# A change to a kernel

A Trainium2 kernel in Tile. Each change is traced through the code before it is run; then its result is given, and at the end why.

## The inputs

From the reference program:

~~~python
D_MODEL = 1024
BATCH = 1
SEQ = 1024
DEPTH = 1
SSD_HEADS = 16
SSD_HEAD_DIM = 64
SSD_WIDTH = SSD_HEADS * SSD_HEAD_DIM
SSD_GROUPS = 2
SSD_STATE = 128
CONV_WIDTH = 4
CHUNK = 128
CONV_CH = SSD_WIDTH + 2 * SSD_GROUPS * SSD_STATE
ATT_HEADS = 16
ATT_HEAD_DIM = 64
ATT_WIDTH = ATT_HEADS * ATT_HEAD_DIM
Q_BLOCK = 128
MIX_WIDTH = SSD_WIDTH + ATT_WIDTH
IN_SIZES = (SSD_WIDTH, CONV_CH, SSD_HEADS, ATT_WIDTH, ATT_WIDTH, ATT_WIDTH, ATT_HEADS)
IN_WIDTH = sum(IN_SIZES)
D_FF = 4 * D_MODEL
EPS = 1e-5
kernel_name = "hymba_ssd_fox_sqrelu_block"
_first_inputs = setup_inputs
_narrow_inputs = setup_inputs
~~~

The reference program's inputs, by name, type and shape:

~~~text
x: float32 [1, 1024, 1024]
norm_mix_w: float32 [1, 1024]
w_in: float32 [1, 1024, 5664]
conv_w: float32 [1, 4, 1536]
conv_b: float32 [1, 1536]
dt_bias: float32 [1, 16]
a_log: float32 [1, 16]
d_skip: float32 [1, 16]
ssd_norm_w: float32 [1, 1024]
f_bias: float32 [1, 16]
w_out: float32 [1, 2048, 1024]
norm_mlp_w: float32 [1, 1024]
w_up: float32 [1, 1024, 4096]
w_down: float32 [1, 4096, 1024]
norm_final_w: float32 [1024]
~~~

## The kernel

This version passes the check below. Parts that the changes do not touch are left out, as marked.

~~~python
from collections import deque
from contextlib import ExitStack
import concourse.bass as bass
import concourse.tile as tile
from concourse import mybir
from concourse._compat import with_exitstack
from concourse.masks import make_identity
F32 = mybir.dt.float32
F32R = mybir.dt.float32r
BF16 = mybir.dt.bfloat16
AF = mybir.ActivationFunctionType
ALU = mybir.AluOpType
AX = mybir.AxisListType
P = 128
T = 1024
D = 1024
NK = D // P
NT = T // P
SSD_W = 1024
NH = 16
HD = 64
GW = 512
GH = 8
COL_Z = 0
COL_X = 1024
COL_B = 2048
COL_C = 2304
COL_DT = 2560
COL_Q = 2576
COL_K = 3600
COL_V = 4624
COL_F = 5648
FF = 4096
NF = FF // P
EPS = 1e-5
NEG = -1e30
FLOOR = -3e38
STAG = 5
VLAG = 4
# ... lines 40 to 59 left out
):
# ... lines 61 to 67 left out
    kept = set()
    class Ordered:
        def __init__(self, engine, key):
            self.engine, self.key = engine, key
        def __getattr__(self, op):
            call = getattr(self.engine, op)
            def run(*args, **kw):
                i = call(*args, **kw)
                if self.key in kept:
                    tc.keep_in_program_order(i)
                return i
            return run
    ve, ac, gp, te, sy = (
        Ordered(e, k)
        for e, k in ((nc.vector, "v"), (nc.scalar, "a"), (nc.gpsimd, "g"), (nc.tensor, "t"), (nc.sync, "s"))
    )
    cp = ctx.enter_context(tc.tile_pool(name="cp", bufs=1))
    mp = ctx.enter_context(tc.tile_pool(name="mp", bufs=1))
    sp = ctx.enter_context(tc.tile_pool(name="sp", bufs=2))
    dp = ctx.enter_context(tc.tile_pool(name="dp", bufs=1, space=bass.MemoryType.DRAM))
    pp = ctx.enter_context(tc.tile_pool(name="pp", bufs=1, space=bass.MemoryType.PSUM))
    BUFS = {"hT": 16, "ws": 2, "w": 6, "q": 12, "v": 4, "p": 4, "p0": 4, "t": 6, "y": 2, "vt": 1}
    PBUFS = {"d": 2, "s": 3, "t": 2, "v": 1}
    def sb(tag, shape, dt, name):
        return mp.tile(shape, dt, name=name, tag=tag, bufs=BUFS[tag])
    def small(shape, tag, name, bufs=4):
        return sp.tile(shape, F32, name=name, tag=tag, bufs=bufs)
    def ps(tag, name):
        return pp.tile([P, 512], F32, name=name, tag=tag, bufs=PBUFS[tag])
    def r32(ap):
        return ap.bitcast(F32)
    xts = []
    def xload(tt):
        xt = sb("q", [P, D], F32, f"x{tt}")
        sy.dma_start(out=xt, in_=xin[tt * P:(tt + 1) * P, :])
        xts.append(xt)
# ... lines 104 to 106 left out
    sy.dma_start(out=mraw, in_=norm_mix_w.rearrange("o (c p) -> (o c) p", p=P))
    ident = cp.tile([P, P], F32, name="ident")
# ... lines 109 to 116 left out
    causal = cp.tile([P, 512], BF16, name="causal")
    ve.memset(causal[:, 0:384], 0.0)
    ve.tensor_copy(causal[:, 384:512], maskf)
    warm = cp.tile([P, 1], F32, name="warm")
    ve.memset(warm, 0.0)
    ac.activation(warm, warm, AF.Exp)
    prm = cp.tile([P, 84], F32, name="prm")
# ... lines 124 to 126 left out
    def conv_wt(j, ct):
        return prm[:, j * 12 + ct:j * 12 + ct + 1]
    def conv_bs(ct):
        return prm[:, 48 + ct:49 + ct]
    def mixw(k):
        return prm[:, 76 + k:77 + k]
    def ssdw(k):
        return prm[:, 60 + k:61 + k]
    def mlpw(k):
        return prm[:, 68 + k:69 + k]
    mhalf = cp.tile([P, 1], F32, name="mhalf")
    ve.memset(mhalf, -0.5)
    def rstd_of(ss, n, name, eps=EPS):
        v = small([P, 1], "rs_v", f"v_{name}")
        gp.tensor_scalar(out=v, in0=ss, scalar1=1.0 / n, scalar2=eps, op0=ALU.mult, op1=ALU.add)
        gp.tensor_tensor(out=v, in0=v, in1=mhalf, op=ALU.pow)
        return v
    def wload(src, name):
        ws = sb("ws", [P, NK, P], F32, f"ws_{name}")
        if not isinstance(src, (list, tuple)):
            src = [(src, 0, P)]
        for s, a, b in src:
            sy.dma_start(out=ws[:, :, a:b], in_=s)
        return ws
    def wsplit(ws, name, th="w", tl="w"):
        wh = sb(th, list(ws.shape), F32R, f"wh_{name}")
        wl = sb(tl, list(ws.shape), F32R, f"wl_{name}")
        m = ws.shape[1] // 2
        for ix in ((slice(None), slice(0, m)), (slice(None), slice(m, 2 * m))):
            gp.tensor_scalar(out=wh[ix], in0=ws[ix], scalar1=1.0, scalar2=1.0, op0=ALU.mult, op1=ALU.mult)
            ve.tensor_tensor(out=wl[ix], in0=ws[ix], in1=r32(wh[ix]), op=ALU.subtract)
        return wh, wl
    def wcols(w, c0, n=P):
        return w[:, c0:c0 + n].rearrange("(k p) c -> p k c", p=P)
# ... lines 161 to 173 left out
    hh = [sb("hT", [P, T], F32R, f"hh{k}") for k in range(NK)]
    hl = [sb("hT", [P, T], F32R, f"hl{k}") for k in range(NK)]
    junk = sb("p", [P, D], F32, "xsq")
    def xscale(tt, by):
        xt = xts[tt]
        ss = small([P, 1], "ss1", f"ss_x{tt}")
        ac.activation(junk, xt, AF.Square, accum_out=ss)
        rs = rstd_of(ss, D, f"x{tt}")
        by.tensor_scalar(out=xt, in0=xt, scalar1=rs, scalar2=1.0, op0=ALU.mult, op1=ALU.mult)
    def xturn(pr, k2):
        pt = ps(("s", "t")[k2 % 2], f"nt_x_{pr}_{k2}")
        for kk in range(2):
# ... lines 186 to 189 left out
        parts = []
# ... lines 191 to 196 left out
        for k, src, dh in parts:
# ... lines 198 to 201 left out
    v_t = sb("p0", [P, NT, 32], F32, "g_v")
    def gates():
        g3 = [P, NT, 32]
        def row(ap):
            return ap.unsqueeze(1).to_broadcast(g3)
        e_t = sb("p0", g3, F32, "g_e")
        ve.scalar_tensor_tensor(out=e_t, in0=v_t, scalar=-1.0, in1=v_t, op0=ALU.mult, op1=ALU.max)
        ac.activation(e_t, e_t, AF.Exp, scale=-1.0)
        s_t = sb("p0", g3, F32, "g_s")
        ve.tensor_scalar_add(s_t, e_t, 2.0)
        ve.reciprocal(s_t, s_t)
        ve.tensor_tensor(out=s_t, in0=s_t, in1=e_t, op=ALU.mult)
        s2_t = sb("p0", g3, F32, "g_s2")
        ve.tensor_tensor(out=s2_t, in0=s_t, in1=s_t, op=ALU.mult)
# ... lines 216 to 221 left out
        ve.scalar_tensor_tensor(out=l_t, in0=l_t, scalar=2.0, in1=s_t, op0=ALU.add, op1=ALU.mult)
        ve.scalar_tensor_tensor(out=s_t, in0=v_t, scalar=0.0, in1=l_t, op0=ALU.max, op1=ALU.add)
# ... lines 224 to 227 left out
        ve.tensor_tensor(out=v_t, in0=s_t, in1=row(hdec), op=ALU.mult)
        sp_t = cp.tile([P, NT, NH], F32, name="g_sp")
# ... lines 230 to 237 left out
    yT_d = dp.tile([2 * SSD_W, T], F32, name="yT_d")
    def mm(out, lhsT, rhs, start=True, stop=True):
        te.matmul(out, lhsT, rhs, start=start, stop=stop)
    def tr(out, in_, idn):
        te.transpose(out, in_, idn)
# ... lines 243 to 248 left out
    def push(prep, body):
        queue.append([list(prep) if prep else [], body])
    def after(n, fn):
        later.append([tick[0] + n, fn])
    def run_later(until):
        due = sorted((x for x in later if x[0] <= until), key=lambda x: x[0])
        later[:] = [x for x in later if x[0] > until]
        for _, fn in due:
            fn()
    def ahead():
        for job in list(queue)[:look[0]]:
            if job[0]:
                job[0].pop(0)()
                return
    def fill(n):
        while n > 0:
            if cur[0] is None:
                if not queue:
                    run_later(1 << 60)
                    return
                job = queue.popleft()
                while job[0]:
                    job[0].pop(0)()
                cur[0] = job[1]()
            try:
                next(cur[0])
                n -= 1
                tick[0] += 1
                run_later(tick[0])
                if tick[0] % every[0] == 0:
                    ahead()
            except StopIteration:
                cur[0] = None
    def drain():
        fill(1 << 30)
    def proj_mm(wh, wl, name, done):
        for th in range(2):
            pd = ps("d", f"pj_{name}_{th}")
            n = 0
            for k in range(NK):
                for a, b in ((wh, hh), (wh, hl), (wl, hh)):
                    mm(pd, a[:, k, :], b[k][:, th * 512:(th + 1) * 512], n == 0, n == 3 * NK - 1)
                    n += 1
                    if n < 3 * NK:
                        yield
            done(th, pd)
            yield
    low = [ve]
    def split_pieces(load, name, w, tag="w", tail=None):
        st = {}
        def first():
            st["s"] = load()
        def half(hf):
            src = st["s"]
            n = src.shape[-1]
# ... lines 304 to 325 left out
    def prep_cols(src, name, w):
        return split_pieces(lambda: wload(src, name), name, w)
    def xbc_job(ct, name, res):
        w = []
        def body():
            raw = sb("p", [P, T], F32, f"raw_{name}")
            def done(th, pd):
                ac.copy(raw[:, th * 512:(th + 1) * 512], pd)
# ... lines 334 to 338 left out
            def tap(s):
                ve.scalar_tensor_tensor(
                    out=acc[:, s:], in0=raw[:, :T - s], scalar=conv_wt(3 - s, ct), in1=acc[:, s:],
                    op0=ALU.mult, op1=ALU.add,
                )
            def last():
                o = sb("q", [P, T], F32, f"xbc_{name}")
                ac.activation(raw, acc, AF.Tanh)
                ve.scalar_tensor_tensor(out=o, in0=raw, scalar=1.0, in1=acc, op0=ALU.add, op1=ALU.mult)
                res[name[:-1] if name[0] != "x" else name[2:]] = o
# ... lines 349 to 379 left out
    def xbc_jobs(g):
        res = {}
        xbc_job(8 + g, f"b{g}", res)
        xbc_job(10 + g, f"c{g}", res)
        xbc_job(4 * g, f"x{g}0", res)
        bc_job(g, res)
        for i in range(1, 4):
            xbc_job(4 * g + i, f"x{g}{i}", res)
        return res
    gw = sb("t", [P, NK, 32], F32, "gw")
    def z_weights(g, cb, nm0, w, gate=False):
# ... lines 391 to 393 left out
        for k0 in range(0, NK, nk):
            m = min(nk, NK - k0)
            nm = f"z{g}_{cb}_{nm0}_{k0}"
            rows = win[k0 * P:(k0 + m) * P]
            def load(rows=rows, nm=nm, m=m):
                ws = sb("p" if gate else "ws", [P, m, 256], F32, f"ws{nm}")
                sy.dma_start(out=ws, in_=wcols(rows, c0, 256))
                return ws
            prep += split_pieces(load, nm, w, "q" if gate and k0 else "w", gw[:, k0:k0 + m, :] if gate else None)
        return prep
    def z_job(g, cb, tts, z, w=None, gate=False):
        prep = None
        nk = 3 if gate else 4
# ... lines 407 to 435 left out
    def hb3(ap):
        return ap.unsqueeze(2).to_broadcast([P, GH, HD])
    def ssd_scan(g, res, z, nfill, pre):
# ... lines 439 to 441 left out
        eb, xd, py_in = {}, {}, {}
        def decay(c, step=0):
            e = sb("p", [P, GH, P], F32, f"eb{g}_{c}")
            sy.dma_start(out=e, in_=cum_d[h0:h0 + GH, c * P:(c + 1) * P].partition_broadcast(P))
            eb[c] = e
            def heads(i0, i1):
                for h in range(i0, i1):
                    cs = tq["cum"][:, c, h0 + h:h0 + h + 1]
                    ac.activation(e[:, h, :], e[:, h, :], AF.Relu, scale=-1.0, bias=cs)
            def expo():
                ac.activation(e, e, AF.Exp, scale=-1.0)
            def times():
                ve.tensor_tensor(
                    out=e, in0=e, in1=cbm[:, c, :].unsqueeze(1).to_broadcast([P, GH, P]), op=ALU.mult
                )
# ... lines 457 to 478 left out
        def put(c):
            yf = py_in.pop(c)
            py = ps("v", f"py{g}_{c}")
            for i in range(4):
                tr(py[:, i * P:(i + 1) * P], yf[:, i * P:(i + 1) * P], ident)
            yt = sb("p0", [P, 4, P], F32, f"yt{g}_{c}")
            ac.copy(yt.rearrange("p i t -> p (i t)"), py)
            sy.dma_start(
                out=yT_d[g * GW:(g + 1) * GW, c * P:(c + 1) * P].rearrange("(i p) t -> p i t", p=P), in_=yt
            )
# ... lines 489 to 519 left out
                t2 = sb("p0", [P, GH, HD], F32, f"yo{nm}")
# ... lines 521 to 531 left out
            yf = sb("p0", [P, GW], F32, f"y{nm}")
# ... lines 533 to 545 left out
    def qk_job(h):
# ... lines 547 to 561 left out
                def dup(o, i):
                    gp.tensor_scalar(
                        out=o, in0=r32(i), scalar1=1.0, scalar2=1.0, op0=ALU.mult, op1=ALU.mult
                    )
                def kpart():
                    ac.copy(k1[64:128, s], pd[64:128])
                    ve.tensor_tensor(
                        out=k2[0:64, s], in0=pd[64:128], in1=r32(k1[64:128, s]), op=ALU.subtract
                    )
# ... lines 571 to 581 left out
        )
    def v_job(pr):
        w = []
        def body():
            v2 = [sb("v", [P, NT, P], F32R, f"v{pr}_{a}") for a in range(2)]
            vts = []
            def done(hf, pd):
                vt = sb("vt", [P, 512], F32, f"vt{pr}_{hf}")
                ac.copy(vt, pd)
                vts.append(vt)
# ... lines 592 to 596 left out
                def split(a):
                    src = p3[:, :, a * HD:(a + 1) * HD]
                    dh = v2[a][:, hf * 4:hf * 4 + 4, 0:HD]
                    dl = v2[a][:, hf * 4:hf * 4 + 4, HD:P]
                    ac.copy(dh, src)
                    ve.tensor_tensor(out=dl, in0=src, in1=r32(dh), op=ALU.subtract)
# ... lines 603 to 617 left out
        nm = f"{h}_{i}"
# ... lines 619 to 626 left out
        last = b == nb - 1
# ... lines 628 to 665 left out
    def tp_step(h, g, j):
        i0 = max(0, j - 4 * g)
        w0 = i0 * P
        tp = ps("t", f"tp{h}_{g}_{j}")
        for ii in range(i0, 4):
            tr(tp[:, ii * P:(ii + 1) * P], scores[h, 4 * g + ii][:, j * P:(j + 1) * P], ident)
        ph = sb("t", [P, 512], F32R, f"ph{h}_{g}_{j}")
        pl = sb("t", [P, 512], F32R, f"pl{h}_{g}_{j}")
        ac.copy(ph[:, w0:], tp[:, w0:])
        ve.tensor_tensor(out=pl[:, w0:], in0=tp[:, w0:], in1=r32(ph[:, w0:]), op=ALU.subtract)
        turned[h, g, j] = ph, pl, w0
# ... lines 677 to 693 left out
    def s_cost(h, i, b):
        w = min((i + 1) * P - b * 512, 512)
        return 2 * max(w, 256)
    EG = 4
    h1 = {}
    def oproj_jobs(eg, row=None):
        w = []
        prep = []
        for e in range(EG):
            ee = eg * EG + e
            def load(ee=ee):
                ws = sb("ws", [P, D], F32, f"wso{ee}")
                sy.dma_start(out=ws, in_=wout[ee * P:(ee + 1) * P, :])
                return ws
# ... lines 708 to 710 left out
        def yload(th, e):
            ee = eg * EG + e
            yr[th, e] = sb("ws", [P, 512], F32, f"yr{ee}_{th}")
            sy.dma_start(out=yr[th, e], in_=yT_d[ee * P:(ee + 1) * P, th * 512:(th + 1) * 512])
# ... lines 715 to 737 left out
        def ytag(th, e):
            if eg == 0:
                return "hT"
            if eg < EG - 1 or th == 0:
                return "vp"[th]
            return "t" if e < 3 else "y"
# ... lines 744 to 786 left out
    sy.dma_start(out=gw[:, :, 0:16], in_=wcols(win, COL_DT, 16))
    sy.dma_start(out=gw[:, :, 16:32], in_=wcols(win, COL_F, 16))
    xload(4)
    xload(5)
    dskip = cp.tile([P, NH], F32, name="dskip")
    sy.dma_start(out=dskip, in_=d_skip[0].partition_broadcast(P))
    hbias = cp.tile([P, 32], F32, name="hbias")
    sy.dma_start(out=hbias[:, 0:16], in_=dt_bias[0].partition_broadcast(P))
    sy.dma_start(out=hbias[:, 16:32], in_=f_bias[0].partition_broadcast(P))
    xload(6)
    xload(7)
    hsgn = cp.tile([P, 32], F32, name="hsgn")
    ve.memset(hsgn[:, 0:16], 1.0)
    ve.memset(hsgn[:, 16:32], -1.0)
    hdec = cp.tile([P, 32], F32, name="hdec")
    ve.memset(hdec[:, 16:32], -1.0)
    sy.dma_start(out=hdec[:, 0:16], in_=a_log[0].partition_broadcast(P))
    praw = sb("t", [76, P], F32, "praw")
    sy.dma_start(out=praw[0:48], in_=conv_w.rearrange("o j (c p) -> (o j c) p", p=P))
    sy.dma_start(out=praw[48:60], in_=conv_b.rearrange("o (c p) -> (o c) p", p=P))
    sy.dma_start(out=praw[60:68], in_=ssd_norm_w.rearrange("o (c p) -> (o c) p", p=P))
    sy.dma_start(out=praw[68:76], in_=norm_mlp_w.rearrange("o (c p) -> (o c) p", p=P))
# ... lines 809 to 823 left out
    for pr in range(4):
# ... lines 825 to 860 left out
    cum_d = dp.tile([16, T], F32, name="cum_d")
    sy.dma_start(out=cum_d, in_=cum_t[0:16])
    cq_d = dp.tile([16, 4, T], F32, name="cq_d")
    ck_d = dp.tile([16, 4, T], F32, name="ck_d")
# ... lines 865 to 867 left out
    ve.tensor_tensor(out=c2, in0=c_t, in1=r32(c1), op=ALU.subtract)
    onr = sb("q", [32, T], F32R, "g_onr")
    ve.tensor_scalar(out=onr, in0=c_t, scalar1=0.0, scalar2=1.0, op0=ALU.mult, op1=ALU.add)
    sy.dma_start(out=cq_d[:, 0, :], in_=r32(c1[16:32]))
    sy.dma_start(out=cq_d[:, 1, :], in_=r32(onr[16:32]))
    sy.dma_start(out=cq_d[:, 2, :], in_=r32(c2[16:32]))
    sy.dma_start(out=cq_d[:, 3, :], in_=r32(onr[16:32]))
# ... lines 875 to 878 left out
    sy.dma_start(out=ck_d[:, 0, :], in_=r32(onr[16:32]))
    sy.dma_start(out=ck_d[:, 1, :], in_=r32(n1[16:32]))
    sy.dma_start(out=ck_d[:, 2, :], in_=r32(onr[16:32]))
    sy.dma_start(out=ck_d[:, 3, :], in_=r32(n2[16:32]))
    ce_d = dp.tile([16, NT], F32, name="ce_d")
# ... lines 884 to 886 left out
    cdb = cp.tile([P, NH, NT], F32, name="cdb")
# ... lines 888 to 895 left out
    for nm in ("cum", "ecum", "dec"):
        tq[nm] = cp.tile([P, NT, NH], F32, name=f"tq_{nm}")
# ... lines 898 to 946 left out
    def width(h, g, j):
        return 512 - P * max(0, j - 4 * g)
    own = {}
    for n, st in enumerate(steps):
# ... lines 951 to 955 left out
        own[st] = c
    target = sum(own[st] for st in steps if st[0] == 3) / 12 + 3072
    debt = 0.0
    tp_step(*steps[0])
    for n, st in enumerate(steps):
        h, g, j = st
        if g == 0 and j == 0:
            if h + 2 < NH:
# ... lines 964 to 969 left out
        if n + 1 < len(steps):
            tp_step(*steps[n + 1])
        debt += max(0.0, target - own[st])
        units = plan.get(st, ())
        total = int(debt / 512)
        debt -= 512 * total
        seq = [("s", u) for u in units]
        if j == 4 * g + 3:
            seq = [("v", st)] + seq + [None]
        else:
            seq = seq + [("v", st)]
        parts = len(seq)
        for k, unit in enumerate(seq):
            fill(total * (k + 1) // parts - total * k // parts)
            if unit is not None:
                (s_bank if unit[0] == "s" else pv_step)(*unit[1])
    kept.discard("t")
    drain()
    for eg in range(1, EG - 1):
        oproj_jobs(eg)
    h1_d = dp.tile([T, D], F32, name="h1_d")
    HK = NK // 2
    gq = {m: [None] * HK for m in ("b11", "b21", "b22", "t1", "t2", "t3", "t4")}
    nts, sq_ss = {}, {}
    def gtile(m, k):
        o = sb("hT" if m in ("b11", "b21", "t1", "t2") else "q", [P, 2, 512], F32R, f"g_{m}_{k}")
        gq[m][k] = o
        return o
    def parts(o, src, low_by):
        ac.copy(o[:, 0], src)
        low_by.tensor_tensor(out=o[:, 1], in0=src, in1=r32(o[:, 0]), op=ALU.subtract)
    def norm_row(tt, dh):
        if tt < NT - 1 and dh == 0:
            return
        if tt not in nts:
            nts[tt] = sb("ws" if tt in (4, 5) else "p", [P, D], F32, f"hn{tt}")
            sq_ss[tt] = small([P, 2], "ss3", f"ss_m{tt}", 8)
        nt, ss = nts[tt], sq_ss[tt]
        if tt == NT - 1:
            sl = slice(dh * 512, (dh + 1) * 512)
            ac.activation(nt[:, sl], h1[tt][:, sl], AF.Square, accum_out=ss[:, dh:dh + 1])
            if dh == 0:
                return
            gp.tensor_tensor(out=ss[:, 0:1], in0=ss[:, 0:1], in1=ss[:, 1:2], op=ALU.add)
        else:
            ac.activation(nt, h1[tt], AF.Square, accum_out=ss[:, 0:1])
        rs = rstd_of(ss[:, 0:1], D, f"m{tt}")
        ve.tensor_scalar_mul(nt, h1[tt], rs)
        sy.dma_start(out=h1_d[tt * P:(tt + 1) * P, :], in_=h1[tt])
    def quarter(m, k, pt, w):
        o = gtile(m, k)
        ac.activation(o[:, 0, :], pt, AF.Copy, scale=w)
        ve.scalar_tensor_tensor(
            out=o[:, 1, :], in0=pt, scalar=w, in1=r32(o[:, 0, :]), op0=ALU.mult, op1=ALU.subtract
        )
    cc, ta = {}, {}
    def left(j):
        k, i = j // 2, j % 2
        kk = k + HK * i
        if i == 0:
            cc[k] = sb("q", [P, 2, 512], F32, f"cc{k}")
        pt = ps("ttv"[j % 3], f"nt_l{kk}")
        for ti in range(4):
            tr(pt[:, ti * P:(ti + 1) * P], nts[ti][:, kk * P:(kk + 1) * P], ident)
        quarter(("b11", "b21")[i], k, pt, mlpw(kk))
        ac.activation(cc[k][:, i, :], pt, AF.Copy, scale=mlpw(kk))
    p12, p22 = {}, {}
    def right_turn(k, hf):
        if k % 2 == 0:
            p12[k // 2, hf] = ps("t", f"nt_r{k}_{hf}")
        if hf == 0:
            p22[k] = ps("sssv"[k], f"nt_r{k + HK}")
        for ti in range(2):
            c0 = (k % 2) * 256 + ti * P
            tr(p12[k // 2, hf][:, c0:c0 + P], nts[4 + 2 * hf + ti][:, k * P:(k + 1) * P], ident)
        for ti in range(2):
            c0 = hf * 256 + ti * P
            kk = k + HK
            tr(p22[k][:, c0:c0 + P], nts[4 + 2 * hf + ti][:, kk * P:(kk + 1) * P], ident)
    def right_sums(k, hf):
        sl = slice(hf * 256, (hf + 1) * 256)
        src = p12[k // 2, hf][:, (k % 2) * 256:(k % 2) * 256 + 256]
        if hf == 0:
            ta[k] = sb("q", [P, 2, 512], F32, f"ta{k}")
        ve.scalar_tensor_tensor(
            out=ta[k][:, 0, sl], in0=src, scalar=mlpw(k), in1=cc[k][:, 0, sl], op0=ALU.mult, op1=ALU.subtract
        )
        ac.activation(cc[k][:, 0, sl], src, AF.Copy, scale=mlpw(k))
        ve.scalar_tensor_tensor(
            out=ta[k][:, 1, sl], in0=p22[k][:, sl], scalar=mlpw(k + HK), in1=ta[k][:, 0, sl],
            op0=ALU.mult, op1=ALU.subtract,
        )
    NPAIR = NF // 2
    U = [P, 2, HK, P]
    uraw, uop = {}, {}
    def up_load(p):
        uraw[p] = []
        for hf in range(2):
            ws = sb("v", [P, HK, 2 * P], F32, f"ws_up{p}_{hf}")
            sy.dma_start(out=ws, in_=wcols(wup[hf * 512:(hf + 1) * 512], p * 2 * P, 2 * P))
            uraw[p].append(ws)
    def up_split(p, m, thrift=False):
        k1, k2 = uraw[p]
        a11, a21, a12, a22 = k1[:, :, 0:P], k1[:, :, P:], k2[:, :, 0:P], k2[:, :, P:]
        ops = uop.setdefault(p, {"a11": a11, "a12": a12, "a22": a22})
        def add(m, x, y, op, by, into=None):
            ops[m] = sb("p0", [P, HK, P], F32, f"us_{m}_{p}") if into is None else into
            by.tensor_tensor(out=ops[m], in0=x, in1=y, op=op)
        if m == "s1" and (thrift or "s1" not in ops):
            add("s1", a21, a22, ALU.add, gp)
        elif m == "s2":
            add("s1", a21, a22, ALU.add, gp)
            add("s2", ops["s1"], a11, ALU.subtract, gp, ops["s1"] if thrift else None)
        elif m == "s3":
            add("s3", a11, a21, ALU.subtract, gp)
        elif m == "s4":
            add("s4", a12, ops["s2"], ALU.subtract, gp if thrift else ve, ops["s2"] if thrift else None)
        o = sb("w", U, F32R, f"uo_{m}_{p}")
        parts(o, ops[m], ve)
        ops[m + "o"] = o
    def up_mm(bank, p, m, b, first):
        o = uop[p][m + "o"]
        n = 0
        for k in range(HK):
            g = gq[b][k]
            for x, y in ((0, 0), (0, 1), (1, 0)):
                n += 1
                te.matmul(
                    bank, o[:, x, k, :], g[:, y, :], start=first and n == 1, stop=n == 3 * HK,
                    skip_group_check=True,
                )
    uc_d = [dp.tile([P, 4, 7, P], F32, name=f"uc_d{p}") for p in range(NPAIR)]
    UM = ("a11", "s1", "s3", "s2", "a12", "s4", "a22")
    def v3(ap):
        return ap.rearrange("p (i t) -> p i t", t=P)
    class Up:
        def __init__(self, p, tags="dst"):
            self.p, self.tags = p, tags
            self.bank, self.st = {}, {}
            self.u3 = None
        def prod(self, c, m, b):
            first = c not in self.bank
            if first:
                self.bank[c] = ps(self.tags["abc".index(c)], f"pu_{c}{self.p}")
            up_mm(self.bank[c], self.p, m, b, first)
            return self.bank[c]
        def view(self, m):
            n = UM.index(m)
            j = n // 2
            if j not in self.st:
                self.st[j] = sb(("p", "p", "ws")[(3 * self.p + j) % 3], [P, 4, 2, P], F32, f"uc{self.p}_{j}")
            return self.st[j][:, :, n % 2, :]
        def tmp(self, nm):
            return sb("t", [P, 512], F32, f"u{nm}_{self.p}")
        def p1(self):
            a = self.prod("a", "a11", "b11")
            self.t1 = sb(("y", "y", "vt")[self.p % 3], [P, 512], F32, f"ut1_{self.p}")
            ac.copy(self.t1, a)
        def p2(self):
            a = self.prod("a", "a12", "b21")
            v = self.view("a11")
            ac.activation(v, v3(a), AF.Relu)
            ac.activation(v, v, AF.Square)
        def p6(self):
            b = self.prod("b", "s2", "t2")
            self.u2 = self.tmp("u2")
            ve.tensor_tensor(out=self.u2, in0=b, in1=self.t1, op=ALU.add)
        def third(self, bank):
            if self.u3 is None:
                self.u3 = self.tmp("u3")
                ve.tensor_tensor(out=self.u3, in0=bank, in1=self.half, op=ALU.add)
            else:
                ve.tensor_tensor(out=self.u3, in0=bank, in1=self.u3, op=ALU.add)
                ac.activation(self.u3, self.u3, AF.Relu)
                ac.activation(self.u3, self.u3, AF.Square)
        def p7(self):
            self.half = self.t1
            self.third(self.prod("b", "s3", "t3"))
        def p5(self):
            self.half = self.t1
            self.third(self.prod("c", "s1", "t1"))
        def p4(self):
            b = self.prod("b", "a22", "t4")
            v = self.view("a12")
            ve.tensor_tensor(out=v, in0=v3(b), in1=v3(self.t1), op=ALU.add)
            ac.activation(v, v, AF.Relu)
            ac.activation(v, v, AF.Square)
        def p3(self):
            c = self.prod("c", "s4", "b22")
            u2 = self.u2
            ve.tensor_tensor(out=u2, in0=c, in1=u2, op=ALU.add)
            ac.activation(u2, u2, AF.Relu)
            ac.activation(u2, u2, AF.Square)
            a21, a22, view = v3(u2), v3(self.u3), self.view
            gp.tensor_tensor(out=view("s3"), in0=view("a11"), in1=a21, op=ALU.subtract)
            gp.tensor_tensor(out=view("s1"), in0=a21, in1=a22, op=ALU.add)
            gp.tensor_tensor(out=view("s2"), in0=view("s1"), in1=view("a11"), op=ALU.subtract)
            gp.tensor_tensor(out=view("s4"), in0=view("a12"), in1=view("s2"), op=ALU.subtract)
            d = uc_d[self.p]
            for j in range(3):
                sy.dma_start(out=d[:, :, 2 * j:2 * j + 2, :], in_=self.st[j])
            sy.dma_start(out=d[:, :, 6, :], in_=a22)
    OP = {"p1": "a11", "p2": "a12", "p6": "s2", "p7": "s3", "p5": "s1", "p4": "a22", "p3": "s4"}
    ups = {}
    def row(tt, dh):
        norm_row(tt, dh)
        if dh == 1 and tt == 3:
            for p in range(2):
                up_load(p)
            for j in range(2 * HK):
                after(24 + 5 * j, lambda j=j: left(j))
            for n, (p, m) in enumerate(((0, "a11"), (1, "a11"), (0, "a12"), (1, "a12"), (0, "s2"), (1, "s2"))):
                after(34 + 9 * n, lambda p=p, m=m: up_split(p, m, True))
            for k in range(HK):
                after(72 + 5 * k, lambda k=k: (right_turn(k, 0), right_sums(k, 0)))
    oproj_jobs(EG - 1, row)
    fill(2 * (EG - 2) * NT * 3 * EG + NT * 3 * EG)
    kept.add("t")
    drain()
    for p in range(2):
        ups[p] = Up(p, "dts")
    ups[0].p1()
    ups[1].p1()
    for k in range(HK):
        right_turn(k, 1)
    for k in range(HK):
        right_sums(k, 1)
        parts(gtile("t2", k), ta[k][:, 1, :], ve)
    ups[0].p2()
    ups[1].p2()
    ups[0].p6()
    ups[1].p6()
    tb = {}
    for k in range(HK):
        tb[k] = sb("t", [P, 512], F32, f"tb{k}_3")
        ve.scalar_tensor_tensor(
            out=tb[k], in0=p22[k], scalar=mlpw(k + HK), in1=cc[k][:, 0, :], op0=ALU.mult, op1=ALU.subtract
        )
        parts(gtile("t3", k), tb[k], ve)
        if k < 2:
            up_split(k, "s3", True)
    for k in range(HK):
        parts(gtile("t1", k), ta[k][:, 0, :], ve)
        tb[k] = sb("t", [P, 512], F32, f"tb{k}_4")
        gp.tensor_tensor(out=tb[k], in0=cc[k][:, 1, :], in1=ta[k][:, 1, :], op=ALU.subtract)
    ups[0].p7()
    ups[1].p7()
    for k in range(HK):
        quarter("b22", k, p22[k], mlpw(k + HK))
    for p in range(2):
        up_split(p, "s1", True)
    ups[0].p5()
    ups[1].p5()
    for k in range(HK):
        parts(gtile("t4", k), tb[k], gp)
    for m, pr in (("a22", "p4"), ("s4", "p3")):
        for p in range(2):
            up_split(p, m, True)
        for p in range(2):
            getattr(ups[p], pr)()
    kept.discard("t")
    for p in range(2, NPAIR - 2):
        up_load(p)
        u = Up(p)
        for m in ("p1", "p6", "p2", "p7", "p5", "p4", "p3"):
            up_split(p, OP[m])
            getattr(u, m)()
    tails = [Up(p) for p in (NPAIR - 2, NPAIR - 1)]
    for u in tails:
        up_load(u.p)
    for m in ("p1", "p2", "p6", "p5", "p7", "p4", "p3"):
        for u in tails:
            up_split(u.p, OP[m], True)
        for u in tails:
            getattr(u, m)()
    CP = 2
    NCH = NPAIR // CP
    draw, dop, us_in = {}, {}, {}
    acc = {}
    wring = ["hT"] * 14 + ["w"] * 6 + ["hT"] * 2
    uring = ["q"] * 4 + ["p"] * 4 + ["ws"] * 2
    nd, nu = [0], [0]
    def down_load(p):
        draw[p] = []
        for f in range(2):
            ws = sb("v", [P, D], F32, f"wsd{p}_{f}")
            sy.dma_start(out=ws, in_=wdown[(2 * p + f) * P:(2 * p + f + 1) * P, :])
            draw[p].append(ws)
    def down_split(p):
        f1, f2 = draw[p]
        b11, b12, b21, b22 = f1[:, 0:512], f1[:, 512:], f2[:, 0:512], f2[:, 512:]
        src = {"b11": b11, "b21": b21, "b22": b22}
        def add(m, x, y, op):
            src[m] = sb("t", [P, 512], F32, f"ds_{m}_{p}")
            gp.tensor_tensor(out=src[m], in0=x, in1=y, op=op)
        def out(m):
            o = sb(wring[nd[0] % len(wring)], [P, 2, 512], F32R, f"do_{m}_{p}")
            nd[0] += 1
            if p < CP:
                parts(o, src[m], ve)
            else:
                hb = ps("s", f"hb_{m}_{p}")
                ac.copy(hb.bitcast(F32R), src[m])
                ac.copy(o[:, 0], src[m])
                ve.tensor_tensor(out=o[:, 1], in0=src[m], in1=hb, op=ALU.subtract)
            dop[p, m] = o
        out("b11")
        add("t1", b12, b11, ALU.subtract)
        out("t1")
        add("t3", b22, b12, ALU.subtract)
        out("t3")
        add("t2", b22, src["t1"], ALU.subtract)
        out("t2")
        out("b21")
        out("b22")
        add("t4", b21, src["t2"], ALU.subtract)
        out("t4")
    def down_in(c, i):
        for a, b in ((0, 4), (4, 7)):
            for p in range(c * CP, (c + 1) * CP):
                o = sb(uring[nu[0] % len(uring)], [P, 2, b - a, P], F32R, f"ui{p}_{i}_{a}")
                nu[0] += 1
                sy.dma_start(out=r32(o[:, 1]), in_=uc_d[p][:, i, a:b])
                ac.copy(o[:, 0], r32(o[:, 1]))
                gp.tensor_tensor(out=o[:, 1], in0=r32(o[:, 1]), in1=r32(o[:, 0]), op=ALU.subtract)
                us_in[p, i, a // 4] = o
    def down_mm(c, i):
        last = c == NCH - 1
        def prod(bank, m, b, first):
            j = UM.index(m)
            n, total = 0, 3 * CP
            for p in range(c * CP, (c + 1) * CP):
                w = dop[p, b]
                u = us_in[p, i, j // 4]
                for x, y in ((0, 0), (0, 1), (1, 0)):
                    n += 1
                    te.matmul(
                        bank, u[:, x, j % 4, :], w[:, y, :], start=first and n == 1,
                        stop=n == total, skip_group_check=True,
                    )
        def read(bank, dst):
            ve.tensor_tensor(out=dst, in0=dst, in1=bank, op=ALU.add)
        h11, h12 = h1[i][:, 0:512], h1[i][:, 512:]
        h21, h22 = h1[i + 4][:, 0:512], h1[i + 4][:, 512:]
        nm = f"{c}_{i}"
        ba = ps("d", f"pn_a{nm}")
        prod(ba, "a11", "b11", True)
        read(ba, h11)
        bb = ps("t", f"pn_b{nm}")
        prod(bb, "s1", "t1", True)
        read(bb, h22)
        bc = ps("d", f"pn_c{nm}")
        prod(bc, "s3", "t3", True)
        read(bc, h22)
        prod(ba, "s2", "t2", False)
        if c == 0:
            acc[i] = sb("p0", [P, 512], F32, f"acc{i}")
            ac.copy(acc[i], ba)
        else:
            read(ba, acc[i])
        if last:
            for dst in (h22, h12, h21):
                gp.tensor_tensor(out=dst, in0=dst, in1=acc[i], op=ALU.add)
        bd = ps("v", f"pn_d{nm}")
        prod(bd, "a12", "b21", True)
        read(bd, h11)
        prod(bb, "s4", "b22", False)
        read(bb, h12)
        if last:
            final(i)
        prod(bc, "a22", "t4", False)
        read(bc, h21)
        if last:
            final(i + 4)
    def final(tt):
        sq = sb("hT", [P, D], F32, f"fsq{tt}")
        ss = small([P, 2], "ss2", f"ss_f{tt}")
        for hf in (1, 0) if tt >= 4 else (0, 1):
            sl = slice(hf * 512, (hf + 1) * 512)
            ac.activation(sq[:, sl], h1[tt][:, sl], AF.Square, accum_out=ss[:, hf:hf + 1])
        gp.tensor_tensor(out=ss[:, 0:1], in0=ss[:, 0:1], in1=ss[:, 1:2], op=ALU.add)
        rs = rstd_of(ss[:, 0:1], D, f"f{tt}")
        for hf in range(2):
            sl = slice(hf * 512, (hf + 1) * 512)
            if hf == 0 or tt == NT - 1:
                ve.scalar_tensor_tensor(
                    out=sq[:, sl], in0=h1[tt][:, sl], scalar=rs, in1=wfb[:, sl], op0=ALU.mult, op1=ALU.mult
                )
            else:
                ac.activation(sq[:, sl], h1[tt][:, sl], AF.Copy, scale=rs)
                gp.tensor_tensor(out=sq[:, sl], in0=sq[:, sl], in1=wfb[:, sl], op=ALU.mult)
            (sy, ac)[hf if tt == NT - 1 else 0].dma_start(out=yout[tt * P:(tt + 1) * P, sl], in_=sq[:, sl])
    for p in range(CP):
        down_load(p)
        down_split(p)
    h1 = {}
    for i in range(4):
        if i < 2:
            down_in(0, i)
        for tt in (i, i + 4):
            h1[tt] = sb("q", [P, D], F32, f"h1b_{tt}")
            sy.dma_start(out=h1[tt], in_=h1_d[tt * P:(tt + 1) * P, :])
    wfb = None
    slots = [(c, i) for c in range(NCH) for i in range(4)]
    for n, (c, i) in enumerate(slots):
        if c + 1 < NCH and i % 2 == 0:
            down_load((c + 1) * CP + i // 2)
        if wfb is None and c == NCH - 1:
            wfb = sb("v", [P, D], F32, "wfb")
            sy.dma_start(out=wfb, in_=norm_final_w.partition_broadcast(P))
        down_mm(c, i)
        if n + 2 < len(slots):
            down_in(*slots[n + 2])
        if c + 1 < NCH and i % 2 == 1:
            down_split((c + 1) * CP + i // 2)
_INS = [
    "x", "norm_mix_w", "w_in", "conv_w", "conv_b", "dt_bias", "a_log", "d_skip", "ssd_norm_w",
    "f_bias", "w_out", "norm_mlp_w", "w_up", "w_down", "norm_final_w",
]
_OUTS = [((1, 1024, 1024), "float32")]
def kernel(**inputs):
# ... lines 1391 to 1397 left out
    for name in _INS:
        a = _np.ascontiguousarray(inputs[name])
        arrays[f"in_{name}_dram"] = a
        args.append(
            nc.dram_tensor(f"in_{name}_dram", a.shape, _mybir.dt.from_np(a.dtype), kind="ExternalInput").ap()
        )
    for i, (shape, dtype) in enumerate(_OUTS):
        dt = _mybir.dt.from_np(_np.dtype(dtype))
        args.append(nc.dram_tensor(f"out_{i}_dram", shape, dt, kind="ExternalOutput").ap())
# ... lines 1407 to 1412 left out
~~~

## The check

Each version is built for the chip and then run in the instruction-level simulator with its race detector on. The run must end, and the outputs must be finite and agree with the reference within bounds. A version can fail by a data race, a semaphore race, a deadlock, NaN or inf, wrong values, a read of memory that it has not written, or a refusal by the build. The simulator fills memory that was never written with NaN and refuses most reads of bytes that still belong to an earlier tile. Tile gives a tile its slot at its first write; tiles of one tag take their slots in the order in which the code first writes them, while other ready work may be reordered; a deadlock over slots is found when the kernel is built. The race detector takes semaphore waits and drains, with what follows from them, as order. Queue order serves between TensorE's matmuls and transposes, except in the row-tile case below; on another engine it does not order a compute instruction's write after an earlier compute instruction's read, whatever the distance. It also counts as data races, when nothing orders them, two engines on one PSUM bank and 32-partition quadrant, reads included; two matmuls from different row tiles of one tiling mode into one bank and quadrant; and two Pool instructions in which different Q7 cores both read or both write the same 16 partitions, the cores being counted from each operand's start partition. A wait on an engine's compute instruction covers its earlier compute instructions. Most reads of SBUF or PSUM bytes last written under another tensor's name are refused, padding included.

## Change 1, to the kernel above

~~~diff
--- before.py
+++ after.py
@@ -1121,59 +1121,72 @@
             return self.st[j][:, :, n % 2, :]
         def tmp(self, nm):
             return sb("t", [P, 512], F32, f"u{nm}_{self.p}")
-        def p1(self):
-            a = self.prod("a", "a11", "b11")
+        def m1(self):
+            self.prod("a", "a11", "b11")
+        def r1(self):
             self.t1 = sb(("y", "y", "vt")[self.p % 3], [P, 512], F32, f"ut1_{self.p}")
-            ac.copy(self.t1, a)
-        def p2(self):
-            a = self.prod("a", "a12", "b21")
+            ac.copy(self.t1, self.bank["a"])
+        def m2(self):
+            self.prod("a", "a12", "b21")
+        def r2(self):
             v = self.view("a11")
-            ac.activation(v, v3(a), AF.Relu)
+            ac.activation(v, v3(self.bank["a"]), AF.Relu)
             ac.activation(v, v, AF.Square)
-        def p6(self):
-            b = self.prod("b", "s2", "t2")
+        def m6(self):
+            self.prod("b", "s2", "t2")
+        def r6(self):
             self.u2 = self.tmp("u2")
-            ve.tensor_tensor(out=self.u2, in0=b, in1=self.t1, op=ALU.add)
+            ve.tensor_tensor(out=self.u2, in0=self.bank["b"], in1=self.t1, op=ALU.add)
         def third(self, bank):
             if self.u3 is None:
                 self.u3 = self.tmp("u3")
-                ve.tensor_tensor(out=self.u3, in0=bank, in1=self.half, op=ALU.add)
+                ve.tensor_tensor(out=self.u3, in0=bank, in1=self.t1, op=ALU.add)
             else:
                 ve.tensor_tensor(out=self.u3, in0=bank, in1=self.u3, op=ALU.add)
                 ac.activation(self.u3, self.u3, AF.Relu)
                 ac.activation(self.u3, self.u3, AF.Square)
-        def p7(self):
-            self.half = self.t1
-            self.third(self.prod("b", "s3", "t3"))
-        def p5(self):
-            self.half = self.t1
-            self.third(self.prod("c", "s1", "t1"))
-        def p4(self):
-            b = self.prod("b", "a22", "t4")
+        def m7(self):
+            self.prod("b", "s3", "t3")
+        def r7(self):
+            self.third(self.bank["b"])
+        def m5(self):
+            self.prod("c", "s1", "t1")
+        def r5(self):
+            self.third(self.bank["c"])
+        def m4(self):
+            self.prod("b", "a22", "t4")
+        def r4(self):
             v = self.view("a12")
-            ve.tensor_tensor(out=v, in0=v3(b), in1=v3(self.t1), op=ALU.add)
+            ve.tensor_tensor(out=v, in0=v3(self.bank["b"]), in1=v3(self.t1), op=ALU.add)
             ac.activation(v, v, AF.Relu)
             ac.activation(v, v, AF.Square)
-        def p3(self):
-            c = self.prod("c", "s4", "b22")
+        def m3(self):
+            self.prod("c", "s4", "b22")
+        def r3(self):
             u2 = self.u2
-            ve.tensor_tensor(out=u2, in0=c, in1=u2, op=ALU.add)
+            ve.tensor_tensor(out=u2, in0=self.bank["c"], in1=u2, op=ALU.add)
             ac.activation(u2, u2, AF.Relu)
             ac.activation(u2, u2, AF.Square)
-            a21, a22, view = v3(u2), v3(self.u3), self.view
+        def sums(self, by=None):
+            a21, a22, view = v3(self.u2), v3(self.u3), self.view
             gp.tensor_tensor(out=view("s3"), in0=view("a11"), in1=a21, op=ALU.subtract)
             gp.tensor_tensor(out=view("s1"), in0=a21, in1=a22, op=ALU.add)
             gp.tensor_tensor(out=view("s2"), in0=view("s1"), in1=view("a11"), op=ALU.subtract)
             gp.tensor_tensor(out=view("s4"), in0=view("a12"), in1=view("s2"), op=ALU.subtract)
             d = uc_d[self.p]
             for j in range(3):
-                sy.dma_start(out=d[:, :, 2 * j:2 * j + 2, :], in_=self.st[j])
-            sy.dma_start(out=d[:, :, 6, :], in_=a22)
-    OP = {"p1": "a11", "p2": "a12", "p6": "s2", "p7": "s3", "p5": "s1", "p4": "a22", "p3": "s4"}
-    ups = {}
+                (by or sy).dma_start(out=d[:, :, 2 * j:2 * j + 2, :], in_=self.st[j])
+            (by or sy).dma_start(out=d[:, :, 6, :], in_=a22)
+        def step(self, n):
+            getattr(self, f"m{n}")()
+            getattr(self, f"r{n}")()
+            if n == 3:
+                self.sums()
+    OP = {1: "a11", 2: "a12", 6: "s2", 7: "s3", 5: "s1", 4: "a22", 3: "s4"}
     def row(tt, dh):
         norm_row(tt, dh)
         if dh == 1 and tt == 3:
+            kept.add("g")
             for p in range(2):
                 up_load(p)
             for j in range(2 * HK):
@@ -1181,73 +1194,111 @@
             for n, (p, m) in enumerate(((0, "a11"), (1, "a11"), (0, "a12"), (1, "a12"), (0, "s2"), (1, "s2"))):
                 after(34 + 9 * n, lambda p=p, m=m: up_split(p, m, True))
             for k in range(HK):
-                after(72 + 5 * k, lambda k=k: (right_turn(k, 0), right_sums(k, 0)))
+                after(74 + 5 * k, lambda k=k: (right_turn(k, 0), right_sums(k, 0)))
     oproj_jobs(EG - 1, row)
     fill(2 * (EG - 2) * NT * 3 * EG + NT * 3 * EG)
     kept.add("t")
     drain()
-    for p in range(2):
-        ups[p] = Up(p, "dts")
-    ups[0].p1()
-    ups[1].p1()
-    for k in range(HK):
-        right_turn(k, 1)
-    for k in range(HK):
-        right_sums(k, 1)
-        parts(gtile("t2", k), ta[k][:, 1, :], ve)
-    ups[0].p2()
-    ups[1].p2()
-    ups[0].p6()
-    ups[1].p6()
+    kept.update("tvag")
+    u0, u1 = pair = [Up(p, "dts") for p in range(2)]
     tb = {}
-    for k in range(HK):
+    def hi(m, k, src):
+        ac.copy(gtile(m, k)[:, 0], src)
+    def lo(m, k, src):
+        o = gq[m][k]
+        ve.tensor_tensor(out=o[:, 1], in0=src, in1=r32(o[:, 0]), op=ALU.subtract)
+    def third_sum(k):
         tb[k] = sb("t", [P, 512], F32, f"tb{k}_3")
         ve.scalar_tensor_tensor(
             out=tb[k], in0=p22[k], scalar=mlpw(k + HK), in1=cc[k][:, 0, :], op0=ALU.mult, op1=ALU.subtract
         )
         parts(gtile("t3", k), tb[k], ve)
-        if k < 2:
-            up_split(k, "s3", True)
-    for k in range(HK):
-        parts(gtile("t1", k), ta[k][:, 0, :], ve)
+    def fourth_sum(k):
         tb[k] = sb("t", [P, 512], F32, f"tb{k}_4")
         gp.tensor_tensor(out=tb[k], in0=cc[k][:, 1, :], in1=ta[k][:, 1, :], op=ALU.subtract)
-    ups[0].p7()
-    ups[1].p7()
+        o = gtile("t4", k)
+        gp.tensor_scalar(out=o[:, 0], in0=tb[k], scalar1=1.0, scalar2=1.0, op0=ALU.mult, op1=ALU.mult)
+        gp.tensor_tensor(out=o[:, 1], in0=tb[k], in1=r32(o[:, 0]), op=ALU.subtract)
+    u0.m1()
+    u0.r1()
+    u1.m1()
+    up_split(0, "s3", True)
+    u1.r1()
     for k in range(HK):
-        quarter("b22", k, p22[k], mlpw(k + HK))
-    for p in range(2):
-        up_split(p, "s1", True)
-    ups[0].p5()
-    ups[1].p5()
+        right_turn(k, 1)
+    up_split(1, "s3", True)
+    u0.m2()
+    u1.m2()
     for k in range(HK):
-        parts(gtile("t4", k), tb[k], gp)
-    for m, pr in (("a22", "p4"), ("s4", "p3")):
-        for p in range(2):
-            up_split(p, m, True)
-        for p in range(2):
-            getattr(ups[p], pr)()
-    kept.discard("t")
+        right_sums(k, 1)
+        parts(gtile("t2", k), ta[k][:, 1, :], ve)
+    u0.r2()
+    u0.m6()
+    u1.m6()
+    third_sum(0)
+    third_sum(1)
+    u1.r2()
+    u0.r6()
+    third_sum(2)
+    third_sum(3)
+    u1.r6()
+    u0.m7()
+    u1.m7()
+    for k in range(HK):
+        fourth_sum(k)
+    for k in range(2):
+        parts(gtile("t1", k), ta[k][:, 0, :], ve)
+        quarter("b22", k, p22[k], mlpw(HK + k))
+    up_split(0, "s1", True)
+    for k in range(2, HK):
+        parts(gtile("t1", k), ta[k][:, 0, :], ve)
+    up_split(1, "s1", True)
+    u0.m5()
+    u1.m5()
+    u0.r7()
+    u1.r7()
+    up_split(0, "a22", True)
+    u0.r5()
+    up_split(1, "a22", True)
+    u1.r5()
+    quarter("b22", 2, p22[2], mlpw(HK + 2))
+    quarter("b22", 3, p22[3], mlpw(HK + 3))
+    u0.m4()
+    u1.m4()
+    up_split(0, "s4", True)
+    u0.r4()
+    up_split(1, "s4", True)
+    u1.r4()
+    u0.m3()
+    u1.m3()
+    kept.clear()
+    kept.add("t")
+    u0.r3()
+    u1.r3()
+    u0.sums()
+    u1.sums()
+    kept.clear()
     for p in range(2, NPAIR - 2):
         up_load(p)
         u = Up(p)
-        for m in ("p1", "p6", "p2", "p7", "p5", "p4", "p3"):
-            up_split(p, OP[m])
-            getattr(u, m)()
+        for n in (1, 6, 2, 7, 5, 4, 3):
+            up_split(p, OP[n])
+            u.step(n)
     tails = [Up(p) for p in (NPAIR - 2, NPAIR - 1)]
     for u in tails:
         up_load(u.p)
-    for m in ("p1", "p2", "p6", "p5", "p7", "p4", "p3"):
+    for n in (1, 2, 6, 5, 7, 4, 3):
         for u in tails:
-            up_split(u.p, OP[m], True)
+            up_split(u.p, OP[n], True)
         for u in tails:
-            getattr(u, m)()
+            getattr(u, f"m{n}")()
+            getattr(u, f"r{n}")()
     CP = 2
     NCH = NPAIR // CP
     draw, dop, us_in = {}, {}, {}
     acc = {}
-    wring = ["hT"] * 14 + ["w"] * 6 + ["hT"] * 2
-    uring = ["q"] * 4 + ["p"] * 4 + ["ws"] * 2
+    wring = ["hT"] * 14 + ["w"] * 6 + ["ws"] * 2
+    uring = ["q"] * 8 + ["p"] * 2
     nd, nu = [0], [0]
     def down_load(p):
         draw[p] = []
@@ -1265,13 +1316,10 @@
         def out(m):
             o = sb(wring[nd[0] % len(wring)], [P, 2, 512], F32R, f"do_{m}_{p}")
             nd[0] += 1
-            if p < CP:
-                parts(o, src[m], ve)
-            else:
-                hb = ps("s", f"hb_{m}_{p}")
-                ac.copy(hb.bitcast(F32R), src[m])
-                ac.copy(o[:, 0], src[m])
-                ve.tensor_tensor(out=o[:, 1], in0=src[m], in1=hb, op=ALU.subtract)
+            hb = ps("v" if p < CP else "s", f"hb_{m}_{p}")
+            ac.copy(hb.bitcast(F32R), src[m])
+            ac.copy(o[:, 0], src[m])
+            ve.tensor_tensor(out=o[:, 1], in0=src[m], in1=hb, op=ALU.subtract)
             dop[p, m] = o
         out("b11")
         add("t1", b12, b11, ALU.subtract)
@@ -1315,7 +1363,7 @@
         ba = ps("d", f"pn_a{nm}")
         prod(ba, "a11", "b11", True)
         read(ba, h11)
-        bb = ps("t", f"pn_b{nm}")
+        bb = ps("t" if c or i else "s", f"pn_b{nm}")
         prod(bb, "s1", "t1", True)
         read(bb, h22)
         bc = ps("d", f"pn_c{nm}")
@@ -1325,11 +1373,14 @@
         if c == 0:
             acc[i] = sb("p0", [P, 512], F32, f"acc{i}")
             ac.copy(acc[i], ba)
-        else:
+        elif not last:
             read(ba, acc[i])
+        if c == NCH - 2:
+            for dst in (h22, h12, h21):
+                gp.tensor_tensor(out=dst, in0=dst, in1=acc[i], op=ALU.add)
         if last:
             for dst in (h22, h12, h21):
-                gp.tensor_tensor(out=dst, in0=dst, in1=acc[i], op=ALU.add)
+                read(ba, dst)
         bd = ps("v", f"pn_d{nm}")
         prod(bd, "a12", "b21", True)
         read(bd, h11)
@@ -1366,8 +1417,11 @@
     for i in range(4):
         if i < 2:
             down_in(0, i)
+        if i == 2:
+            for u in tails:
+                u.sums()
         for tt in (i, i + 4):
-            h1[tt] = sb("q", [P, D], F32, f"h1b_{tt}")
+            h1[tt] = sb(("hT", "q", "q", "p")[i], [P, D], F32, f"h1b_{tt}")
             sy.dma_start(out=h1[tt], in_=h1_d[tt * P:(tt + 1) * P, :])
     wfb = None
     slots = [(c, i) for c in range(NCH) for i in range(4)]
~~~

### Trace

1. Hunks in order.
- `Up`: each `pN` splits into `mN` (matmuls) and `rN` (bank read). The GpSimd sums and the `uc_d[p]` stores move into `sums()`. `step(3)` calls `sums()`.
- `row`: `kept.add("g")`; `right_turn(k, 0)` is delayed from 72 to 74.
- First pair: new interleaving under `kept.update("tvag")`. It touches, among others, tags t, w, q, hT and PSUM d, t, s, v.
- Tails loop: calls `m{n}` and `r{n}` only, with no `sums()`.
- `wring` ends in `ws`×2 instead of `hT`×2. `uring` becomes q×8 + p×2.
- `out`: `hb` is used for every p, in PSUM tag v when p < 2.
- `down_mm`: `bb` is in tag s for slot (0,0). The `acc` add moves to c == 6; at c == 7 `ba` is read directly.
- `tails` sums run at i == 2 of the h1 loop. `h1b` tags become hT, q, q, p.

2. Are the stores of `uc_d[14]`, `uc_d[15]` traced before their reads? NPAIR = 16 and the tails are p = 14, 15. `u.sums()` runs at i == 2. Their reader `down_in(7, i)` is traced in the slot loop at n + 2 ≥ 28. `down_in(0, 0..1)` reads only `uc_d[0]` and `uc_d[1]`, written by `u0.sums()` and `u1.sums()`. The write precedes the read in every case.

3. Is each bank read between the right matmuls?
- Bank a: m1, r1, m2, r2 for both u0 and u1.
- Bank b: m6, r6, m7, r7, m4, r4. For u1, `u1.r6()` precedes `u1.m7()` and `u1.r7()` precedes `u1.m4()`.
- Bank c: m5, r5, m3, r3.
- u3 = r7 (b + t1), then r5 (+c), as in the old code.
- Thrift aliasing: s2 is formed in the s1 tile. `up_split(p,"s1",True)` makes a fresh tile, and s4 later overwrites `ops["s2"]` after `s2o` is made.
- The `gq` operands t2, t3, t1, t4, b22 are all traced before m6, m7, m5, m4, m3. `fourth_sum` overwrites `tb[k]` after the t3 parts are traced.

The values hold.

4. PSUM slots in the first pair (tags "dts").
- d: 2 slots for the two a banks.
- t: `p12[0,1]` and `p12[1,1]` are released by `right_sums(k,1)`, which is traced before `u0.m6()` takes t.
- s: 3 slots held by `p22[0..2]`. `quarter("b22", k…)` for k = 0, 1 precedes `u0.m5()` and `u1.m5()`, freeing two. `p22[2]` keeps the third until after r5.

No cycle arises here.

5. Tag w (6 slots) in the first pair. Six tiles are live after the delayed splits.
- `u0.m1` frees one for s3_0, and `u1.m1` frees one for s3_1.
- m2, m6 and m7 free six more, ahead of s1_0, s1_1, a22_0, a22_1, s4_0, s4_1.

Each split finds a slot freed by a matmul traced earlier.

6. Tag t (6 slots) in the first pair. The write order is tb0_3, tb1_3, u2_0, tb2_3, tb3_3, u2_1, then tb0..3_4, u3_0, u3_1. The tb_3 tiles die at their `parts`. Each tb_4 dies inside its own `fourth_sum`, since the t4 tile is written there. That write needs a q slot. Live q tiles are cc×4, ta×4 and t3×4, which makes 12, plus any h1 in q; the h1 tags are in `oproj_jobs`, left out. At k = 0, `tb0_4` is the last reader of `cc[0]` (its half 0 was read in `third_sum(0)`), so that slot goes to t4_0. The same holds for each k. b22_0 follows `parts(t1_0, ta[0])`, which frees ta0. b22_2 and b22_3 follow the ta2 and ta3 releases. The q count fits on the printed lines.

7. Tails hold their tiles until `sums()`.
- `view` tags for p = 14: (42+j)%3 = j, so st0 is in p, st1 in p, st2 in ws. For p = 15 (45+j) the mapping is the same.
- UM indices: a11 → j 0, a12 (n = 4) → j 2, s3 and s2 → j 1.
- Before `sums`, st0 (r2) and st2 (r4) of both tails are written. That is p ×2 and ws ×2.
- `"ws": 2`, so both ws slots are held until the stores `dma_start(out=d[...], in_=self.st[j])` in `sums`.
- t holds u2 and u3 for both tails, 4 of 6 slots.

8. Who needs ws or t before `sums`?
- `down_split(0)` and `down_split(1)` use wring indices 0–13, all hT.
- The ws entries are indices 20 and 21, in `down_split(3)` at n = 3, traced after `sums`.
- t in `down_split`: two slots are free. t1 takes one. t3 takes the other and dies at `out("t3")`. t2 takes t3's slot and is t1's last reader. t4 takes t1's slot. Two slots suffice.

9. Tag p (4 slots).
- `down_in(0,0)` uses nu 0–3 and `down_in(0,1)` uses nu 4–7, all q.
- At i == 2, `sums` writes st1 of each tail, so p reaches 4 of 4. The stores then release all four.
- At i == 3, h1[3] and h1[7] take p for the rest of the kernel, leaving 2.
- `uring` has p×2 per ring of 10, which matches.

10. Tag q (12 slots). h1[1], h1[5], h1[2], h1[6] hold 4 for good, leaving 8.
- The first writes are ui×4, ui×4, h1[1], h1[5], h1[2], h1[6], which makes 12. They need all earlier q tiles (t3, t4, b22) released, and the tails' matmuls do that without any down work.
- After `down_mm(0,0)`, `down_in(0,2)` uses nu 8, 9 (p) and 10, 11 (q), with four q freed.
- After `down_mm(0,1)`, nu 12–15 have 2 + 4 free.
- At any point two slots' inputs (8 tiles) are live in a ring of 10, so at most 8 q and at most 2 p.

It fits at every trip.

11. Tag hT (16 slots).
- dop 0–13 take 14 and h1[0], h1[4] take 2, making 16.
- Chunk 1 uses indices 14–19 (w), 20–21 (ws), then 22–27, which wrap to hT.
- `down_split(2)` at n = 1 uses nd 14–20. `down_split(3)` at n = 3 uses nd 21–27, traced after `down_mm(0,3)`, which frees chunk 0's 14 hT.
- In general, at `down_split` for i = 1, 14 live tiles plus 7 new make 21 ≤ 22 consecutive ring entries, and at i = 3 the old chunk is dead.
- `fsq` in chunk 7: nd 98–111 map to indices 10–21, 0, 1, so 6 hT are in use and room remains.
- `[P,2,512]` F32R is 4096 B per partition, the same as the ws slot `[P,NK,P]` fp32.

12. `hb` in PSUM v, one slot. Each `hb` is written by ScalarE and read by VectorE within one tile, and the chain serialises. The first `bd` follows the 14 `hb`. `bb` in s at (0,0) finds 3 slots, since the tails use "dst" (b in s) and r4 releases them. The PSUM write has a 4-byte dtype, and the subtract has one PSUM input. GpSimd in `fourth_sum` touches SBUF only, and all operands start at partition 0.

13. `acc` arithmetic. At c = 6, `not last` adds `ba` to `acc`, then `acc` (chunks 0–6) goes into h22, h12, h21. At c = 7, `ba` is read into the same three, all before `final(i)`. The total is unchanged. `acc` ×4 fill p0 (4 slots), and the tails' p0 tiles die in `up_split`.

14. `kept.add("g")` pins GpSimd to trace order. The delayed `left` callbacks trace ahead of the `right_turn(·,0)` ones, as before. The rest depends on `oproj_jobs`, which is left out.

15. Weighing. No fault is certain on the printed lines. The riskiest new access is `gtile("t4", k)` into a full q tag under kept order; it is closed by `tb[k] = cc[k][:,1,:] - ta…` releasing `cc[k]` first. The next risk is the exactly full p, q, ws and hT tags, which the counts in steps 8–11 close. A slot deadlock through unseen h1 tags is possible. The forecast is a pass.

Verdict before the run: it passes the check (chance of passing: 66 in 100).

### Result

The version passed the check. It also gave the right result on a Trainium2 chip.

## Why change 1 passed

A near version deadlocked:

~~~text
DeadlockException: Deadlock detected!
Tile g_b22_0_10773 (needed by I-10774, InstActivation from kernel.py::75) is waiting for a slot of tag 'q' of pool 'mp' (bufs=12); all of that tag's slots are held by g_t3_0_10704, g_t3_1_10709, g_t3_2_10719, g_t3_3_10724, g_t4_0_10755, g_t4_1_10760, g_t4_2_10765, g_t4_3_10770, ta0_10493, ta1_10513, ta2_10528, ta3_10547.
Tile ws_up3_0_11085 (needed by I-11086, InstDMACopy from kernel.py::75) is waiting for a slot of tag 'v' of pool 'mp' (bufs=4); all of that tag's slots are held by ws_up0_1_10253, ws_up1_1_10257, ws_up2_0_10937, ws_up2_1_10939.
[cut]
~~~

From that version to this one:

~~~diff
--- before.py
+++ after.py
@@ -1247,9 +1247,9 @@
     for k in range(HK):
         fourth_sum(k)
-    quarter("b22", 0, p22[0], mlpw(HK))
-    quarter("b22", 1, p22[1], mlpw(HK + 1))
-    parts(gtile("t1", 0), ta[0][:, 0, :], ve)
+    for k in range(2):
+        parts(gtile("t1", k), ta[k][:, 0, :], ve)
+        quarter("b22", k, p22[k], mlpw(HK + k))
     up_split(0, "s1", True)
-    for k in range(1, HK):
+    for k in range(2, HK):
         parts(gtile("t1", k), ta[k][:, 0, :], ve)
     up_split(1, "s1", True)
~~~

The tightest place is tag q (`"q": 12`) in the first pair. After `fourth_sum(0..3)` it holds t3×4, t4×4 and ta×4, which is 12, exactly the holders that the near version's message lists. The t3 and t4 tiles are operands of every later pair, so only a ta tile can give up a slot. `ta[k]` is last read by `parts(gtile("t1", k), ta[k][:, 0, :], ve)`, whose output sits in hT and needs no q slot.

The deciding rule comes from the code and the message: under `kept.update("tvag")` ScalarE and VectorE keep program order, so a first write into a full tag must come after the instructions on its own engine that the release of some slot needs. The near version traced `quarter("b22", 0, p22[0], mlpw(HK))` first. Its activation I-10774 waited for a q slot for g_b22_0, while the `ac.copy` in `parts` that ta0's release needs stood behind it on ScalarE. The wait of ws_up3_0 on tag v likely follows from that stall. The build found the cycle, so no program existed.

This version puts `parts(gtile("t1", k), …)` before `quarter("b22", k, …)` for k = 0, 1, so each b22 tile has a freed slot. b22 2 and 3 come after the `range(2, HK)` loop. The tag ends at t3, t4, b22: 12 of 12.

The trace in hindsight. Step 6 decided it: "b22_0 follows `parts(t1_0, ta[0])`, which frees ta0". Step 15 ranked the t4 write riskiest; the near version broke at b22_0.

Step 8 is false in "indices 20 and 21, in `down_split(3)` at n = 3": index 20 falls in `down_split(2)` (nd 14–20) at n = 1, and only 21 in `down_split(3)`. Both still follow `sums`. Step 11's "6 hT are in use" omits h1[0] and h1[4]; the count is 8 of 16.

Steps 6 and 14 rested on `oproj_jobs`, left out. The message's twelve holders include no h1 tile, and the build's success settles the slot-deadlock doubt of step 15.

To carry over. When a change interleaves work by hand and pins engines to program order, count each tag's live tiles at every first write. Where the tag is full, check that the last reader of some holder is traced before that write.
